# Paired expert weight loads in the MoE stream: ring homes, load semaphores and DRAM layout

A Trainium2 kernel in raw Bass, reviewed for correctness before it was run.

## The reference

~~~python
import jax, jax.numpy as jnp
from jax import lax
import numpy as np
D_MODEL = 1024
BATCH = 1
SEQ = 256
DEPTH = 2
GRID_W = 64
CTX_LEN = 256
HEAD_DIM = 64
A_HEADS = 8
A_KV_HEADS = 2
A_GROUP = A_HEADS // A_KV_HEADS
B_HEADS = 4
C_GROUPS = 4
C_GROUP_DIM = 64
C_WIDTH = C_GROUPS * C_GROUP_DIM
POOL_WINDOWS = (2, 4, 8, 16)
NA_WIN_ROWS = 8
NA_WIN_COLS = 16
Q_BLOCK = 128
ROPE_THETA = 10000.0
AXIS_ROPE_DIM = HEAD_DIM // 2
N_BRANCHES = 3
D_FF = 2816
N_EXPERTS = 8
TOP_K = 2
D_FF_EXPERT = 3584
N_DENSE_LAYERS = (DEPTH + 1) // 2
N_MOE_LAYERS = DEPTH // 2
EPS = 1e-6
A_Q = A_HEADS * HEAD_DIM
A_KV = A_KV_HEADS * HEAD_DIM
B_W = B_HEADS * HEAD_DIM
IN_SPLITS = (A_Q, A_KV, A_KV, B_W, B_W, B_W, C_WIDTH, N_BRANCHES * D_MODEL)
IN_COLS = sum(IN_SPLITS)
kernel_name = "hybrid_parallel_gqa_natten_pool_moe_diffusion"
def rms_norm(x, g):
    xf = x.astype(jnp.float32)
    y = xf * lax.rsqrt(jnp.mean(xf * xf, axis=-1, keepdims=True) + EPS)
    return (y * g.astype(jnp.float32)).astype(x.dtype)
def modulate(h, shift, scale):
    return h * (1 + scale) + shift
def axial_rope_tables(n_tok):
    t = jnp.arange(n_tok, dtype=jnp.int32)
    pos = jnp.stack([t // GRID_W, t % GRID_W], axis=-1).astype(jnp.float32)
    inv_freq = ROPE_THETA ** (-jnp.arange(0, AXIS_ROPE_DIM, 2, dtype=jnp.float32) / AXIS_ROPE_DIM)
    ang = pos[:, :, None] * inv_freq[None, None, :]
    return jnp.cos(ang), jnp.sin(ang)
def apply_axial_rope(x, cos, sin):
    B, S, H, _ = x.shape
    xr = x.reshape(B, S, H, 2, 2, AXIS_ROPE_DIM // 2).astype(jnp.float32)
    x1, x2 = xr[..., 0, :], xr[..., 1, :]
    cs = cos[None, :, None]
    sn = sin[None, :, None]
    out = jnp.stack([x1 * cs - x2 * sn, x2 * cs + x1 * sn], axis=-2)
    return out.reshape(x.shape).astype(x.dtype)
def gqa_core(q, k, v):
    s = jnp.einsum('bqkgd,bnkd->bkgqn', q, k).astype(jnp.float32) * (HEAD_DIM ** -0.5)
    p = jax.nn.softmax(s, axis=-1).astype(v.dtype)
    return jnp.einsum('bkgqn,bnkd->bqkgd', p, v)
def gqa_axial_attention(q_x, k_x, v_x, q_c, k_c, v_c, cos, sin):
    B, S = q_x.shape[:2]
    q_x = apply_axial_rope(q_x, cos, sin)
    k_x = apply_axial_rope(k_x, cos, sin)
    k_all = jnp.concatenate([k_c, k_x], axis=1)
    v_all = jnp.concatenate([v_c, v_x], axis=1)
    qb = q_x.reshape(B, S // Q_BLOCK, Q_BLOCK, A_KV_HEADS, A_GROUP, HEAD_DIM).transpose(1, 0, 2, 3, 4, 5)
    o = lax.map(lambda qblk: gqa_core(qblk, k_all, v_all), qb)
    o_x = o.transpose(1, 0, 2, 3, 4, 5).reshape(B, S, A_Q)
    o_c = None
    if q_c is not None:
        L = q_c.shape[1]
        o_c = gqa_core(q_c.reshape(B, L, A_KV_HEADS, A_GROUP, HEAD_DIM), k_c, v_c).reshape(B, L, A_Q)
    return o_x, o_c
def neighbourhood_attention(q_x, k_x, v_x, q_c, k_c, v_c, rel_bias):
    B, S = q_x.shape[:2]
    rows = S // GRID_W
    wr = min(NA_WIN_ROWS, rows)
    n_win = wr * NA_WIN_COLS
    qg = q_x.reshape(B, rows, GRID_W, B_HEADS, HEAD_DIM)
    kg = k_x.reshape(B, rows, GRID_W, B_HEADS, HEAD_DIM)
    vg = v_x.reshape(B, rows, GRID_W, B_HEADS, HEAD_DIM)
    col = np.arange(GRID_W)
    col_start = np.clip(col - NA_WIN_COLS // 2, 0, GRID_W - NA_WIN_COLS)
    col_idx = col_start[:, None] + np.arange(NA_WIN_COLS)[None, :]
    dc_idx = col_idx - col[:, None] + (NA_WIN_COLS - 1)
    bias_c = rel_bias[:, :, dc_idx]
    scale = HEAD_DIM ** -0.5
    def one_row(r):
        rs = jnp.clip(r - wr // 2, 0, rows - wr)
        k_rows = lax.dynamic_slice_in_dim(kg, rs, wr, axis=1)
        v_rows = lax.dynamic_slice_in_dim(vg, rs, wr, axis=1)
        k_win = k_rows[:, :, col_idx]
        v_win = v_rows[:, :, col_idx]
        q_row = lax.dynamic_index_in_dim(qg, r, axis=1, keepdims=False)
        dr_idx = rs + jnp.arange(wr) - r + (NA_WIN_ROWS - 1)
        bias = jnp.take(bias_c, dr_idx, axis=1).transpose(0, 2, 1, 3)
        s_win = jnp.einsum('bjhd,brjchd->bhjrc', q_row, k_win).astype(jnp.float32) * scale
        s_win = (s_win + bias[None].astype(jnp.float32)).reshape(B, B_HEADS, GRID_W, n_win)
        s_ctx = jnp.einsum('bjhd,blhd->bhjl', q_row, k_c).astype(jnp.float32) * scale
        p = jax.nn.softmax(jnp.concatenate([s_win, s_ctx], axis=-1), axis=-1).astype(v_x.dtype)
        p_win = p[..., :n_win].reshape(B, B_HEADS, GRID_W, wr, NA_WIN_COLS)
        p_ctx = p[..., n_win:]
        o = jnp.einsum('bhjrc,brjchd->bjhd', p_win, v_win) + jnp.einsum('bhjl,blhd->bjhd', p_ctx, v_c)
        return o.reshape(B, GRID_W, B_W)
    o = lax.map(one_row, jnp.arange(rows))
    o_x = o.transpose(1, 0, 2, 3).reshape(B, S, B_W)
    o_c = None
    if q_c is not None:
        L = q_c.shape[1]
        o_c = gqa_core(q_c[:, :, :, None, :], k_c, v_c).reshape(B, L, B_W)
    return o_x, o_c
def pool_mixer(u, w, scale):
    B, N, _ = u.shape
    ug = u.reshape(B, N, C_GROUPS, C_GROUP_DIM)
    csum = jnp.cumsum(ug.astype(jnp.float32), axis=1)
    csum = jnp.concatenate([jnp.zeros((B, 1, C_GROUPS, C_GROUP_DIM), jnp.float32), csum], axis=1)
    t = np.arange(N)[:, None]
    win = np.array(POOL_WINDOWS)[None, :]
    lo = np.clip(t - win // 2, 0, N)
    hi = np.clip(t - win // 2 + win, 0, N)
    g = np.arange(C_GROUPS)[None, :]
    cnt = (hi - lo).astype(np.float32)[None, :, :, None]
    mean = (csum[:, hi, g] - csum[:, lo, g]) / cnt
    d = (mean - ug.astype(jnp.float32)).astype(u.dtype)
    y = jnp.einsum('bngc,gcd->bngd', d, w)
    return y.reshape(B, N, C_WIDTH) * scale
def branch_merge(y_a, y_b, y_c, gates, w_pa, w_pb, w_pc, w_out):
    g_a, g_b, g_c = jnp.split(gates, N_BRANCHES, axis=-1)
    m = (jax.nn.sigmoid(g_a) * (y_a @ w_pa) + jax.nn.sigmoid(g_b) * (y_b @ w_pb)
         + jax.nn.sigmoid(g_c) * (y_c @ w_pc))
    return m @ w_out
def token_mixers(px, pc, q_g, k_g, rel_bias, pool_w, pool_scale, w_pa, w_pb, w_pc, w_out, cos, sin, want_ctx):
    offs = np.cumsum(IN_SPLITS)[:-1].tolist()
    aq, ak, av, bq, bk, bv, cu, gates = jnp.split(px, offs, axis=-1)
    caq, cak, cav, cbq, cbk, cbv, ccu, cgates = jnp.split(pc, offs, axis=-1)
    def heads(t, h):
        return t.reshape(t.shape[0], t.shape[1], h, HEAD_DIM)
    qa = rms_norm(heads(aq, A_HEADS), q_g)
    ka = rms_norm(heads(ak, A_KV_HEADS), k_g)
    cka = rms_norm(heads(cak, A_KV_HEADS), k_g)
    cqa = rms_norm(heads(caq, A_HEADS), q_g) if want_ctx else None
    y_a, cy_a = gqa_axial_attention(qa, ka, heads(av, A_KV_HEADS), cqa, cka, heads(cav, A_KV_HEADS), cos, sin)
    cqb = heads(cbq, B_HEADS) if want_ctx else None
    y_b, cy_b = neighbourhood_attention(heads(bq, B_HEADS), heads(bk, B_HEADS), heads(bv, B_HEADS),
                                        cqb, heads(cbk, B_HEADS), heads(cbv, B_HEADS), rel_bias)
    y_c = pool_mixer(cu, pool_w, pool_scale)
    out_x = branch_merge(y_a, y_b, y_c, gates, w_pa, w_pb, w_pc, w_out)
    out_c = None
    if want_ctx:
        cy_c = pool_mixer(ccu, pool_w, pool_scale)
        out_c = branch_merge(cy_a, cy_b, cy_c, cgates, w_pa, w_pb, w_pc, w_out)
    return out_x, out_c
def swiglu(h, w1, w3, w2):
    return (jax.nn.silu(h @ w1) * (h @ w3)) @ w2
def moe_swiglu(h, router_w, router_b, w1, w3, w2):
    logits = (h @ router_w).astype(jnp.float32) + router_b.astype(jnp.float32)
    top_val, top_idx = lax.top_k(logits, TOP_K)
    top_p = jax.nn.softmax(top_val, axis=-1)
    combine = jnp.sum(jax.nn.one_hot(top_idx, N_EXPERTS, dtype=jnp.float32) * top_p[..., None], axis=-2)
    out = jnp.zeros_like(h)
    for e in range(N_EXPERTS):
        out = out + combine[..., e:e + 1].astype(h.dtype) * swiglu(h, w1[e], w3[e], w2[e])
    return out
def setup_inputs(seed: int = 0) -> dict:
    key = jax.random.key(seed)
    ks = jax.random.split(key, 32)
    f32 = jnp.float32
    D = D_MODEL
    def nrm(k, shape, scale):
        return jax.random.normal(k, shape, f32) * scale
    return {
        "x": nrm(ks[0], (BATCH, SEQ, D), 1.0),
        "c": nrm(ks[1], (BATCH, D), 1.0),
        "ctx": nrm(ks[2], (BATCH, CTX_LEN, D), 1.0),
        "c_ctx": nrm(ks[3], (D,), 1.0),
        "w_mod": nrm(ks[4], (DEPTH, D, 6 * D), 0.5 * D ** -0.5),
        "b_mod": nrm(ks[5], (DEPTH, 6 * D), 0.02),
        "norm1_g": 1.0 + nrm(ks[6], (DEPTH, D), 0.02),
        "norm2_g": 1.0 + nrm(ks[7], (DEPTH, D), 0.02),
        "w_in": nrm(ks[8], (DEPTH, D, IN_COLS), D ** -0.5),
        "q_norm_g": 1.0 + nrm(ks[9], (DEPTH, HEAD_DIM), 0.02),
        "k_norm_g": 1.0 + nrm(ks[10], (DEPTH, HEAD_DIM), 0.02),
        "na_rel_bias": nrm(ks[11], (DEPTH, B_HEADS, 2 * NA_WIN_ROWS - 1, 2 * NA_WIN_COLS - 1), 0.5),
        "pool_w": nrm(ks[12], (DEPTH, C_GROUPS, C_GROUP_DIM, C_GROUP_DIM), C_GROUP_DIM ** -0.5),
        "pool_scale": 1.0 + nrm(ks[13], (DEPTH, C_WIDTH), 0.1),
        "w_branch_a": nrm(ks[14], (DEPTH, A_Q, D), A_Q ** -0.5),
        "w_branch_b": nrm(ks[15], (DEPTH, B_W, D), B_W ** -0.5),
        "w_branch_c": nrm(ks[16], (DEPTH, C_WIDTH, D), C_WIDTH ** -0.5),
        "w_out": nrm(ks[17], (DEPTH, D, D), D ** -0.5),
        "ffn_w1": nrm(ks[18], (N_DENSE_LAYERS, D, D_FF), D ** -0.5),
        "ffn_w3": nrm(ks[19], (N_DENSE_LAYERS, D, D_FF), D ** -0.5),
        "ffn_w2": nrm(ks[20], (N_DENSE_LAYERS, D_FF, D), D_FF ** -0.5),
        "router_w": nrm(ks[21], (N_MOE_LAYERS, D, N_EXPERTS), D ** -0.5),
        "router_b": nrm(ks[22], (N_MOE_LAYERS, N_EXPERTS), 0.01),
        "moe_w1": nrm(ks[23], (N_MOE_LAYERS, N_EXPERTS, D, D_FF_EXPERT), D ** -0.5),
        "moe_w3": nrm(ks[24], (N_MOE_LAYERS, N_EXPERTS, D, D_FF_EXPERT), D ** -0.5),
        "moe_w2": nrm(ks[25], (N_MOE_LAYERS, N_EXPERTS, D_FF_EXPERT, D), D_FF_EXPERT ** -0.5),
        "final_g": 1.0 + nrm(ks[26], (D,), 0.02),
    }
def reference(x, c, ctx, c_ctx, w_mod, b_mod, norm1_g, norm2_g, w_in, q_norm_g, k_norm_g, na_rel_bias,
              pool_w, pool_scale, w_branch_a, w_branch_b, w_branch_c, w_out, ffn_w1, ffn_w3, ffn_w2,
              router_w, router_b, moe_w1, moe_w3, moe_w2, final_g):
    S = x.shape[1]
    L = ctx.shape[1]
    cos, sin = axial_rope_tables(S)
    xc = ctx
    silu_c = jax.nn.silu(c)
    silu_cc = jax.nn.silu(c_ctx)
    for layer in range(DEPTH):
        want_ctx = layer < DEPTH - 1
        mod = silu_c @ w_mod[layer] + b_mod[layer]
        cmod = silu_cc @ w_mod[layer] + b_mod[layer]
        sh1, sc1, g1, sh2, sc2, g2 = jnp.split(mod[:, None, :], 6, axis=-1)
        csh1, csc1, cg1, csh2, csc2, cg2 = jnp.split(cmod, 6, axis=-1)
        hx = modulate(rms_norm(x, norm1_g[layer]), sh1, sc1)
        hc = modulate(rms_norm(xc, norm1_g[layer]), csh1, csc1)
        mx, mc = token_mixers(hx @ w_in[layer], hc @ w_in[layer], q_norm_g[layer], k_norm_g[layer],
                              na_rel_bias[layer], pool_w[layer], pool_scale[layer], w_branch_a[layer],
                              w_branch_b[layer], w_branch_c[layer], w_out[layer], cos, sin, want_ctx)
        x = x + g1 * mx
        hx = modulate(rms_norm(x, norm2_g[layer]), sh2, sc2)
        if want_ctx:
            xc = xc + cg1 * mc
            hc = modulate(rms_norm(xc, norm2_g[layer]), csh2, csc2)
            h_all = jnp.concatenate([hc, hx], axis=1)
        else:
            h_all = hx
        if layer % 2 == 0:
            i = layer // 2
            f = swiglu(h_all, ffn_w1[i], ffn_w3[i], ffn_w2[i])
        else:
            i = layer // 2
            f = moe_swiglu(h_all, router_w[i], router_b[i], moe_w1[i], moe_w3[i], moe_w2[i])
        if want_ctx:
            xc = xc + cg2 * f[:, :L]
            fx = f[:, L:]
        else:
            fx = f
        x = x + g2 * fx
    return rms_norm(x, final_g)
_drawn_inputs = setup_inputs
def setup_inputs(seed=0):
    import zlib
    import numpy as np
    out = dict(_drawn_inputs(seed))
    spreads = {}
    factors = {'norm1_g': 7.039,
     'norm2_g': 3.814,
     'q_norm_g': 8.0,
     'k_norm_g': 8.0,
     'na_rel_bias': 5.724,
     'router_b': 4.63,
     'final_g': 2.79}
    for name, (base, spread) in spreads.items():
        noise = np.random.default_rng([zlib.crc32(name.encode()), seed]).standard_normal(out[name].shape)
        drawn = base * np.exp(spread * noise) if base else spread * noise
        out[name] = __import__('jax').numpy.asarray(drawn.astype(out[name].dtype))
    for name, factor in factors.items():
        out[name] = (out[name] * factor).astype(out[name].dtype)
    return out
~~~

## The kernel before

This version passed the check below.

Parts that the change does not touch are left out, as marked.

~~~python
from contextlib import ExitStack
import numpy as np
import concourse.bass as bass
from concourse import mybir
F32 = mybir.dt.float32
F32R = mybir.dt.float32r
I32 = mybir.dt.int32
ALU = mybir.AluOpType
ACT = mybir.ActivationFunctionType
AX = mybir.AxisListType.X
P = 128
D = 1024
DC = D // P
S = 256
T = 2 * S
CTX, LAT = 0, 1
DEPTH = 2
HD = 64
GRID_W = 64
KEY_TILES = T // P
F_DENSE = 2816
FC = F_DENSE // P
PART_CHUNKS = (8, 8, 6)
N_EXPERTS = 8
F_EXPERT = 3584
GROUPS = F_EXPERT // 512
SLOTS = 96
PASSES = -(-S // SLOTS)
EPS = 1e-6
SLAB = 2048
RING = 3
MOE_RING = 16
OVER_RING = 14
BANKS = 5
MASKED = -1e30
CONST_COLS = {}
# ... lines 37 to 42 left out
N_CONST = _at
N_FIRST_CONST = CONST_COLS["perm"][0]
VEC_COLS = {}
# ... lines 46 to 53 left out
N_VEC = _at
W_IN_Q = (0, 1)
W_IN_KV, W_IN_BQ, W_IN_BK, W_IN_BV, W_IN_U, W_IN_GATE = 2, 3, 4, 5, 6, 7
MOD_PAIRS = 24
MOD_AT_START = range(4)
START_PAIRS = (0, 2, 1, 3)
# ... lines 60 to 68 left out
MOD_FIRST = 4
# ... lines 70 to 75 left out
OUT_OF_RING = [mod_beside(0, _s) for _s in range(len(attention_steps(0))) if _s % 3 == 1 and mod_beside(0, _s)]
MOD_GROUPS = 5
ROW_SLABS = [(part, i) for part in range(MOD_GROUPS, 12) for i in range(4)]
ROW_STREAMS = [2 if part <= 7 else 1 for part, _ in ROW_SLABS]
def row_sums(r):
    return 2 * sum(ROW_STREAMS[:r])
ROW_LOADS = {4: 3, 7: 1, 9: 1, 11: 1, 13: 1, 14: 1, 15: 1, 16: 1, 17: 1, 19: 1, 21: 1, 23: 1, 25: 2, 26: 2, 27: 2,
             28: 2, 29: 1, 30: 3, 32: 2}
assert sum(ROW_LOADS.values()) == len(ROW_SLABS)
LAST_BLOCKS = {(0, 2): [("out", 0, _j, _m) for _j in (2, 3) for _m in range(2)],
               (1, 1): [("down", 2, _j, _m) for _j in (2, 3) for _m in range(2)]}
IN_ORDER = [(0, 1, 2, 3, 4, 5, 6), (W_IN_BK, W_IN_KV, 0, 1, W_IN_BQ, W_IN_BV, W_IN_U)]
# ... lines 88 to 194 left out
SLABS, FILLS = schedule()
SPLITS = {k: n for n, k in enumerate(k for k in SLABS if is_split(k))}
OWN_PLACE = {("w1", 0, 0): 2, ("in", 1, W_IN_BK): 3, ("w3", 0, 0): 4, ("in", 1, W_IN_KV): 4}
IN_TURN = [k for k in SPLITS if k not in OWN_PLACE]
SPLIT_PLACE = {**{k: n % 2 for n, k in enumerate(IN_TURN)}, **OWN_PLACE}
def place_before(key):
    if key in OWN_PLACE or IN_TURN.index(key) < 2:
        return None
    return IN_TURN[IN_TURN.index(key) - 2]
SHARED = [("in", 0, 0), ("in", 0, 1), ("out", 0, 3), ("w2", 2, 3)]
SHARED += [("in", 1, s) for s in (1, W_IN_BQ, W_IN_BV, W_IN_U, *range(W_IN_GATE, 19))]
SHARED += [(kind, 1, j) for kind in ("proj", "out") for j in range(4)]
SHARED.sort(key=SPLITS.get)
def last_fill(slab):
    kind = slab[0]
    if kind == "in":
        _, layer, s = slab
        if s >= W_IN_GATE:
# ... lines 213 to 215 left out
        return ("in", layer, (("q", 1), ("q", 3), ("av", 1), ("bq", 1), bk, ("bv", 1), ("u", 1))[s])
    if kind == "proj":
        return ("proj", slab[1], slab[2], 2, 1)
    if kind == "out":
        last = ("out", slab[1], slab[2], 1)
    elif kind in ("w1", "w3"):
        last = slab + (1,)
    else:
        last = ("down", slab[1], slab[2], 1)
    return last if last in FILLS else last + (LAT,)
EXPERT_SLABS = []
for _g in range(GROUPS):
    EXPERT_SLABS += [("up", _g, _i) for _i in range(4)]
    if _g:
        EXPERT_SLABS += [("down", _g - 1, _i) for _i in range(2)]
EXPERT_SLABS += [("down", GROUPS - 1, _i) for _i in range(2)]
EXPERT_AT = {k: n for n, k in enumerate(EXPERT_SLABS)}
N_EXPERT_SLABS = len(EXPERT_SLABS)
ROUNDS = N_EXPERT_SLABS // OVER_RING
assert ROUNDS * OVER_RING == N_EXPERT_SLABS
STREAM_ROUNDS = N_EXPERTS * N_EXPERT_SLABS // MOE_RING
assert STREAM_ROUNDS * MOE_RING == N_EXPERTS * N_EXPERT_SLABS
STEPS = N_EXPERTS * GROUPS
STREAM = []
for _n in range(STEPS):
    STREAM += [("up", _n, _i) for _i in range(4)]
    if _n:
        STREAM += [("down", _n - 1, _i) for _i in range(2)]
STREAM += [("down", STEPS - 1, _i) for _i in range(2)]
STREAM_AT = {k: n for n, k in enumerate(STREAM)}
assert len(STREAM) == N_EXPERTS * N_EXPERT_SLABS
SCATTER_AT, GATHER_AT = 2, 5
PHASES = DC // 2
HALF_PHASES = PHASES // 2
RANK_AT = (0, 5, 1, 2, 6, 3, 4, 7)
WIDE = 5
SLOTS_AT = [SLOTS if rank < WIDE else 64 for rank in RANK_AT]
assert PASSES * SLOTS >= S + SLOTS - min(SLOTS_AT)
GATHERS = ((0,), (1, 2), (4, 3), (5, 6), (7,))
PLACE_AT = (0, 1, 2, 1, 0, 1, 2, 0)
GATHER_OF = {e: n for n, experts in enumerate(GATHERS) for e in experts}
GATHERED_BEFORE = N_EXPERTS - len(GATHERS)
def groups_at(e):
    return SLOTS_AT[e] // 32
def next_gather(e):
    n = GATHER_OF[e] + 1
    return n if e == max(GATHERS[n - 1]) and n < len(GATHERS) else None
def build(nc, a):
    with ExitStack() as ctx:
        base = -(-nc.sbuf_base // 32) * 32
        def at(name, kb, shape, dt=F32):
            return nc.alloc_sbuf_tensor_at(name, shape, dt, offset=base + -(-int(kb * 1024) // 32) * 32)
        def sem(name):
            return ctx.enter_context(nc.semaphore(name))
        def psum(name, shape):
            return ctx.enter_context(nc.psum_tensor(name, shape, F32))
        ring = [at(f"slab{i}", 8 * i, [P, DC, 256]) for i in range(RING)]
        w_hi = [at(f"w_hi{i}", kb, [P, DC, 256], F32R) for i, kb in enumerate((24, 32, 64, 148, 168))]
        w_lo = [at(f"w_lo{i}", kb, [P, DC, 256], F32R) for i, kb in enumerate((40, 48, 56, 156, 176))]
# ... lines 275 to 277 left out
        Y = at("Y", 56, [P, DC, T])
        Y_LO = at("Y_LO", 56, [P, DC, T], F32R)
        Y_HI = at("Y_HI", 168, [P, DC, T], F32R)
        BK = at("BK", 72, [P, 2, T])
        V = at("V", 76, [P, KEY_TILES, 384])
        U = at("U", 82, [P, KEY_TILES, 256])
        BQ = at("BQ", 86, [P, 2, T])
        QK = at("QK", 90, [P, 5, T])
        M = at("M", 164, [P, 2, T])
        M_HI = at("M_HI", 72, [P, DC, T], F32R)
        M_LO = at("M_LO", 148, [P, DC, T], F32R)
        GATE = at("GATE", 88, [P, 6, T])
        HID_HI = at("HID_HI", 56, [P, 8, T], F32R)
        HID_LO = at("HID_LO", 72, [P, 8, T], F32R)
        HID = at("HID", 88, [P, 4, T])
        SILU = at("SILU", 96, [P, 2, T])
        H_LO = at("H_LO", 100, [P, DC, T], F32R)
        XT = at("XT", 116, [P, DC, T])
        H_HI = at("H_HI", 132, [P, DC, T], F32R)
        BIAS = at("BIAS", 148, [P, 2, 4, S])
        POOL = at("POOL", 156, [P, 2, 4, S])
        PR = at("PR", 164, [P, 2, 2, T])
        PT = at("PT", 172, [P, 4, 4, S])
        QK_SQ = at("QK_SQ", 164, [P, 4, T])
        Q_SUMS = at("Q_SUMS", 172, [P, T])
        K_TOK = at("K_TOK", 184, [P, KEY_TILES, P])
        K_TOK_SQ = at("K_TOK_SQ", 186, [P, KEY_TILES, P])
        SQ_SUM, SQ = ({k: at(f"{n}{k[0]}{k[1]}", kb_ if k in ((0, 2), (1, 1)) else late if k == (1, 2) else kb, [P, T])
                       for k in ((0, 1), (0, 2), (1, 1), (1, 2))}
                      for n, kb, kb_, late in (("SQ_SUM", 176, 96, 168), ("SQ", 180, 98, 170)))
        TMP = at("TMP", 184, [P, 2, T])
        DT = at("DT", 164, [P, 2, T])
        H_FIRST = at("H_FIRST", 168, [P, 4, T])
        H_NEW = at("H_NEW", 88, [P, 4, T])
        PW = at("PW", 188, [P, 2, P])
        LOGITS = at("LOGITS", 184, [P, S])
        COND_ROW = at("COND_ROW", 164, [P, 2, D])
        row_slab = [at(f"row_slab{i}", kb, [P, 2, D]) for i, kb in enumerate((172, 180, 148))]
        CONST = at("CONST", 189, [P, N_CONST])
        VEC = at("VEC", 195, [P, N_VEC])
        kb = 195 + N_VEC * 4 / 1024
        small = {}
        for name, n in (("cond", 34 * DC), ("modrow", 512), ("mod0", 96), ("mod1", 96), ("scale1", 2 * DC), ("scale2", 2 * DC),
                        ("rms", 4), ("rrms", 4), ("qks", 32), ("qkr", 32), ("k_sums", 8), ("k_rms", 8), ("k_rrms", 8),
                        ("gq8", 1), ("router", 32 * DC), ("router_bias", N_EXPERTS),
                        ("sqrt", 1), ("mx", 48), ("nm", 48), ("rs", 48), ("ri", 48), ("t1", S)):
            kb = -(-kb * 1024 // 32) * 32 / 1024
            small[name] = at(f"s_{name}", kb, [P, n])
            kb += n * 4 / 1024
        assert kb <= 207, kb
        late_kb = [56, 64, 88, 96, 104] + [8 * ((len(SLABS) + i) % RING) for i in range(RING)] + [24, 32, 40, 48, 72, 80, 141, 173]
        moe_slab = [at(f"moe_slab{i}", kb_, [P, 2, 1024]) for i, kb_ in enumerate(late_kb)]
        assert len(moe_slab) == MOE_RING
        HTOK_HI = at("HTOK_HI", 152, [P, 2, D], F32R)
        HTOK_LO = at("HTOK_LO", 116, [P, DC, T], F32R)
        HE = at("HE", 132, [P, 3, DC, SLOTS])
        SE = at("SE", 160, [P, 2, 384])
        GT = at("GT", 163, [P, 2, 384])
        GE = at("GE", 166, [P, 2, 3, P])
        YTOK_HI = at("YTOK_HI", 112, [SLOTS, D], F32R)
        YTOK_LO = at("YTOK_LO", 169, [SLOTS, D], F32R)
        YLAST = at("YLAST", 182.5, [SLOTS, 256])
        YMOVED = at("YMOVED", 182.5, [64, 512])
        SLOT_W = at("SLOT_W", 184.75, [SLOTS, 2])
        ONEHOT = at("ONEHOT", 181, [P, 2, 2, SLOTS], F32R)
        WEIGHTED = at("WEIGHTED", 188, [P, 2, SLOTS])
        SCATTER = at("SCATTER", 187, [SLOTS, S], F32R)
        R1 = at("R1", 183, [P, 2, 8])
        CMP = at("CMP", 183.25, [P, 2, 8, 8])
        CMP2 = at("CMP2", 149, [P, 2, 8, 8])
        RANK, SEL, EX, POS1 = (at(n, 149.5 + i / 8, [P, 2, 8]) for i, n in enumerate(
            ("RANK", "SEL", "EX", "POS1")))
        W, POS = (at(n, 150 + i / 8, [P, 2, N_EXPERTS + 1]) for i, n in enumerate(("W", "POS")))
        PERM, MIXED = at("PERM", 185, [P, 8, 8]), at("MIXED", 185.25, [P, 2, 8, 8])
        KEY, PLACED, ORDERF, COUNT_AT = (at(n, 186 + i / 16, [P, 8]) for i, n in enumerate(
            ("KEY", "PLACED", "ORDERF", "COUNT_AT")))
        ORDER = at("ORDER", 186.25, [P, 8], I32)
        W_AT, POS_AT, POS_OVER = (at(n, 186.5 + i / 8, [P, 2, N_EXPERTS + 1]) for i, n in enumerate(
            ("W_AT", "POS_AT", "POS_OVER")))
        RM, RSUM, RINV = (at(n, 150.5 + i / 8, [P, 2]) for i, n in enumerate(("RM", "RSUM", "RINV")))
        COUNT = at("COUNT", 151, [P, 8], I32)
        COUNTF = at("COUNTF", 151.125, [P, 8])
        MAXF = at("MAXF", 151.25, [P, 1])
        MAXI = at("MAXI", 151.375, [P, 1], I32)
        OUT = at("OUT", 132, [P, DC, S])
        SQF = at("SQF", 0, [P, DC, S])
        RMSF, RINVF = at("RMSF", 8, [P, S]), at("RINVF", 9, [P, S])
# ... lines 365 to 371 left out
        MOD = [small["mod0"], small["mod1"]]
# ... lines 373 to 400 left out
        L = range(DEPTH)
# ... lines 402 to 458 left out
        def wait_parts(eng, key):
            eng.wait_ge(lo_pool, SPLITS[key] + 1)
            if key in SHARED:
                eng.wait_ge(lo_dve, SHARED.index(key) + 1)
        def low_part(eng, engine, key, lo_col, hi_col, done):
            n, at = SPLITS[key], SLABS[key]
            eng.wait_ge(hi_ready, n + 1)
            eng.wait_ge(slab_in[at % RING], 16 * (at // RING + 1))
            raw, hi, lo = (t[:].rearrange("p k n -> p (k n)")[:, lo_col:hi_col]
                           for t in (ring[at % RING], w_hi[SPLIT_PLACE[key]], w_lo[SPLIT_PLACE[key]]))
            engine.tensor_tensor(lo, raw, hi.bitcast(F32), ALU.subtract).then_inc(done, 1)
        def dve_cols(key):
            return slab_size(key) // 2 if key in SHARED else 0
        def slab_size(key):
            return PART_CHUNKS[key[1]] * 256 if key[0] == "w2" else SLAB
        LOW_BY_DVE = (0, 3, 4)
        LOW_BY_POOL = (1, 2, 5, 6, 7)
        def wait_first_h_low(eng, c):
            if c in LOW_BY_DVE:
                eng.wait_ge(h_lo_dve[0, 1], LOW_BY_DVE.index(c) + 1)
            else:
                eng.wait_ge(h_lo_ready, LOW_BY_POOL.index(c) + 1)
        def wait_h_low(eng, key, c, s):
            eng.wait_ge(h_lo_dve[key], DC * s + c + 1)
        def stream_cols(s):
            return slice(S * s, S * s + S)
        def x_range(layer):
            return (0, T) if layer == 0 else (S, T)
        def root_col(layer, j, g, stream):
            tiles, first = (4, 2 * stream) if layer == 0 else (2, 0)
            return 2 * (j * tiles + first) + g
        def streams_of(layer):
            return (CTX, LAT) if layer == 0 else (LAT,)
        def lat_col(layer):
            return S if layer == 0 else 0
        def wait_expert_slab(eng, k, i):
            eng.wait_ge(moe_in[k % OVER_RING], i * (16 * ROUNDS) + 16 * (STREAM_ROUNDS - N_EXPERTS * ROUNDS + k // OVER_RING + 1))
        def wait_stream_slab(eng, k):
            eng.wait_ge(moe_in[k % MOE_RING], 16 * (k // MOE_RING + 1))
        def wait_slab_used(eng, k, i):
            eng.wait_ge(slab_used, i * N_EXPERT_SLABS + k + 1)
        up = [bank[0], bank[1]]
        down = [bank[2], bank[3]]
        gath = [bank[4], turned[0]]
        wt_bank = pv_bank
        last_gath = gath + [up[1], turned[1]]
        scatter_banks = gath + [turned[1], gath[0]]
        pair_gath = gath + [turned[1], wt_bank]
        first_gath = gath + down
        LAST_CHUNKS = (6, 7)
        def most_tokens(eng):
            eng.wait_ge(counts_ready, 2)
            return eng.value_load(MAXI[0:1, 0:1], min_val=0, max_val=S + SLOTS)
        def overflow_steps(eng, most, body, skip, final):
            with eng.If(most > SLOTS):
                eng.wait_ge(out_done, 16 * DC // 2)
                with eng.Fori(0, N_EXPERTS) as e:
                    count = eng.value_load(COUNT[0:1, bass.ds(e, 1)], min_val=0, max_val=S + SLOTS)
                    for again in range(1, PASSES):
                        i = e * (PASSES - 1) + (N_EXPERTS + again - 1)
                        with eng.If(count > SLOTS * again):
                            body(e, i, again)
                            eng.wait_ge(x_added, i * 4 + 4)
                            eng.sem_inc(step_over, 1)
                        with eng.Else():
                            skip()
# ... lines 525 to 527 left out
        def _(sp):
            def slab_source(key):
                kind = key[0]
                if kind == "mod":
                    return a["w_mod"][key[1]]
                if kind == "in":
                    return a["w_in"][key[1] * 19 + key[2]]
                if kind == "proj":
                    return a["w_proj"][key[1] * 4 + key[2]]
                if kind == "out":
                    return a["w_out"][key[1] * 4 + key[2]]
                _, part, i = key
                if kind in ("w1", "w3"):
                    return a["ffn_" + kind][sum(PART_CHUNKS[:part]) // 2 + i]
                return a[f"ffn_w2_{part}"][i]
            def load_slab(n, key):
# ... lines 544 to 549 left out
                dst = ring[n % RING].rearrange("p k n -> p (k n)")[:, 0:slab_size(key)]
                sp.dma_start(dst, slab_source(key)).then_inc(slab_in[n % RING], 16)
            order = list(SLABS)
            def start_mod(i):
# ... lines 554 to 556 left out
            def side_load(i):
# ... lines 558 to 562 left out
                for m in range(2):
                    sp.dma_start(side_slab[2 * (n % 2) + m][:].rearrange("p k n -> p (k n)"), a["w_mod"][2 * i + m])\
                        .then_inc(side_in[n % 2], 16)
            ffn_at = SLABS["w1", 0, 0]
            row_at = iter(range(len(ROW_SLABS)))
            def row_loads(n):
# ... lines 569 to 586 left out
            for n in range(2, len(order)):
                if n == RING:
                    sp.dma_start(CONST[:, N_FIRST_CONST:N_CONST], a["consts"][:, N_FIRST_CONST:N_CONST])\
                        .then_inc(rest_of_consts_in, 16)
                if order[n] == ("in", 1, W_IN_BV):
                    wait_full(sp, last_fill(("in", 1, W_IN_BK)))
                    sp.dma_start(POOL[:].rearrange("p a g n -> p (a g n)"), a["pool_mat"]).then_inc(pool_in[1], 16)
                    sp.dma_start(BIAS[:].rearrange("p a h n -> p (a h n)"), a["rel_bias"][1]).then_inc(bias_in[1], 16)
                load_slab(n, order[n])
                if n >= ffn_at:
                    row_loads(n - ffn_at)
                if order[n][0] == "mod" and order[n][1] % 2 == 0:
                    i = order[n][1] // 2
                    if i == MOD_FIRST + 2:
                        side_load(i - 1)
                        side_load(i + 1)
                    elif i > MOD_FIRST + 2 and i + 1 in OUT_OF_RING:
                        side_load(i + 1)
            def expert_load(k, e):
                kind, g, i = EXPERT_SLABS[k]
                if kind == "up":
                    src, row, n = a["moe_up"], (4 * g + i) * P, GROUPS * 4 * P
                else:
                    src, row, n = a["moe_w2"], (2 * g + i) * P, GROUPS * 2 * P
                sp.dma_start(moe_slab[k % OVER_RING][:].rearrange("p k n -> p (k n)"),
                             src[bass.ds(e * n + row, P), :]).then_inc(moe_in[k % OVER_RING], 16)
            def expert_head(e):
                for k in range(OVER_RING):
                    expert_load(k, e)
            def expert_rest(e, i):
                for k in range(OVER_RING, N_EXPERT_SLABS):
                    wait_slab_used(sp, k - OVER_RING, i)
                    expert_load(k, e)
            def expert_at(p):
                sp.wait_ge(order_ready, 1)
                return sp.value_load(ORDER[0:1, p:p + 1], min_val=0, max_val=N_EXPERTS - 1)
            expert_of = {}
            def stream_load(k):
                kind, n, i = STREAM[k]
                p, g = divmod(n, GROUPS)
                src, each = (a["moe_up"], 4) if kind == "up" else (a["moe_w2"], 2)
                row = (each * g + i) * P
                if p:
                    if p not in expert_of:
                        expert_of[p] = expert_at(p)
                    rows = src[bass.ds(expert_of[p] * (GROUPS * each * P) + row, P), :]
                else:
                    rows = src[row:row + P, :]
                sp.dma_start(moe_slab[k % MOE_RING][:].rearrange("p k n -> p (k n)"), rows)\
                    .then_inc(moe_in[k % MOE_RING], 16)
            wait_taken(sp, ("proj", 1, 3, 2, 1))
            for k in range(5):
                stream_load(k)
            for k in range(RING):
                wait_parts(sp, ("out", 1, 4 - RING + k))
                stream_load(5 + k)
            wait_full(sp, ("out", 1, 3, 1))
            for k in range(5 + RING, MOE_RING):
                stream_load(k)
            for k in range(MOE_RING, len(STREAM)):
                sp.wait_ge(slab_used, k - MOE_RING + 1)
                stream_load(k)
            def overflow(e, i, again):
                expert = sp.value_load(ORDER[0:1, bass.ds(e, 1)], min_val=0, max_val=N_EXPERTS - 1)
                expert_head(expert)
                expert_rest(expert, i)
            def final(again):
                for c in (0, 6, 2, 4):
                    if c in LAST_CHUNKS:
                        sp.wait_ge(out_pool, 2 * again + 2)
                    else:
                        sp.wait_ge(out_ready, 6 * again + c + 2)
                    sp.dma_start(a["out"][:, S * c:S * (c + 2)], OUT[:, c:c + 2, :].rearrange("p k n -> p (k n)"))\
                        .then_inc(out_done, 16)
                if again:
                    sp.wait_ge(out_done, 16 * DC)
            most = most_tokens(sp)
            final(0)
            overflow_steps(sp, most, overflow, lambda: [sp.sem_inc(s, 16 * ROUNDS) for s in moe_in[0:OVER_RING]], final)
            sp.wait_ge(out_done, 16 * DC // 2)
        @block.gpsimd
# ... lines 668 to 723 left out
        def _(pe):
# ... lines 725 to 731 left out
            def slab(key):
# ... lines 733 to 735 left out
                n = SLABS[key]
                pe.wait_ge(slab_in[n % RING], 16 * (n // RING + 1))
                return (ring[n % RING],)
            mm = nc.tensor.matmul
            def piece(parts, *at):
                return [t[at] for t in parts]
            def products(out, lhs, rhs, start, stop):
# ... lines 743 to 746 left out
                return mm(out, lhs[1], rhs[0], start=False, stop=stop)
            def split_chain(out, pairs):
                last = len(pairs) - 1
                for k, (lhs, rhs) in enumerate(pairs):
                    ins = products(out, lhs, rhs, k == 0, k == last)
                return ins
            def chain(out, pairs):
                last = len(pairs) - 1
                for k, (lhs, rhs) in enumerate(pairs):
# ... lines 756 to 790 left out
            BESIDE_GATHER = 2
# ... lines 792 to 845 left out
            def second_in_proj():
                ALL = slice(None)
# ... lines 848 to 883 left out
            def first_in_proj():
                layer = 0
                lo, hi = x_range(layer)
                ALL = slice(None)
# ... lines 888 to 927 left out
                for s in range(2):
                    pe.wait_ge(lo_dve, SHARED.index(keys[s]) + 1)
                    for k in range(4, DC):
                        if s == 0:
# ... lines 932 to 1085 left out
            BRANCH_CHUNKS = (range(0, 4), range(4, 6), range(6, 8))
# ... lines 1087 to 1281 left out
            def up_slab(i, w, he, rows, groups=3):
                for kk in range(2):
# ... lines 1284 to 1286 left out
                    ins = token_groups(up, [HE[:, he, k, 32 * t:32 * t + 32] for t in range(groups)], w[:, kk, :],
                                        k == 0, k == DC - 1)
                ins.then_inc(slab_used, 1)
            def down_slab(n, i, w, made, groups=3):
                g = n % GROUPS
                pe.wait_ge(ge_ready, made)
                for kk in range(2):
# ... lines 1294 to 1298 left out
                    else:
                        ins = narrow_column_groups(down[0], rows, w[:, kk, :], first, last)
                ins.then_inc(slab_used, 1)
            def wait_tokens_out(e, n, groups=3):
                need = (1, 1, 2, 3) if groups == 3 else (1, 2, 2, 3)
# ... lines 1304 to 1359 left out
            def expert(e, i, again):
# ... lines 1361 to 1370 left out
                for g in range(GROUPS):
                    rows = HALF_PHASES * (i - GATHERED_BEFORE) if g == 0 else None
                    if g:
                        pe.wait_ge(gt_ready, i * GROUPS + g)
                    for half in range(2):
                        up_slab(half, slab_of(("up", g, half)), 0, rows)
# ... lines 1377 to 1428 left out
        def _(act):
            af = nc.scalar.activation
            hi_of = iter(SPLITS)
            def high_part():
                key = next(hi_of)
                act.wait_ge(slab_in[SLABS[key] % RING], 16 * (SLABS[key] // RING + 1))
                if place_before(key):
                    wait_full(act, last_fill(place_before(key)))
# ... lines 1437 to 1603 left out
            def attention(layer):
# ... lines 1605 to 1621 left out
                def turned_copy(n):
                    p, t = steps[n]
                    for g in range(2):
# ... lines 1625 to 1630 left out
                        else:
                            dst = PT[:, (2 * p + g) % 4, 0:2, :]
                            src = turned[g][:].rearrange("p (t n) -> p t n", t=2)
                        af(dst, src, ACT.Copy).then_inc(turned_out[layer], 1)
                def result(p):
                    branch, j, stream = pairs[p]
                    chunk = j if branch == "A" else 4 + j
                    col = lat_col(layer) if stream == LAT else 0
                    act.wait_ge(pv_full[layer], p + 1)
                    af(Y[:, chunk, col:col + S], pv_bank[:, 0:S], ACT.Copy).then_inc(y_ready[layer], 1)
                def ended(n):
                    return last_step(layer, n) if n >= 0 else None
# ... lines 1643 to 1737 left out
            def narrow_silu(n):
                af(SE[:, n % 2, 0:256].rearrange("p (b n) -> p b n", b=2),
                   up[0][:].rearrange("p (b w n) -> p b w n", b=2, w=2)[:, :, 0, :], ACT.Silu).then_inc(se_ready, 1)
            def silu(n):
                af(SE[:, n % 2, 0:256].rearrange("p (b n) -> p b n", b=2),
                   up[0][:].rearrange("p (b w n) -> p b w n", b=2, w=2)[:, :, 0, :], ACT.Silu)
                af(SE[:, n % 2, 256:384], up[1][:, 0:P], ACT.Silu).then_inc(se_ready, 1)
            def token_high_parts(e):
                weight = SLOT_W[:, e % 2:e % 2 + 1]
# ... lines 1747 to 1775 left out
            def stream():
                for n in range(STEPS):
                    e, g = divmod(n, GROUPS)
                    gather = next_gather(e) if g == GATHER_AT else None
                    if gather:
                        for j in range(0, PHASES, 2):
                            gathered_out(PHASES * gather + j + 1, j, PLACE_AT[GATHERS[gather][0]], len(GATHERS[gather]), pair_gath[j])
                    act.wait_ge(slab_used, STREAM_AT["up", n, 3] + 1)
                    (silu if groups_at(e) == 3 else narrow_silu)(n)
                    if e and g == 0:
                        act.wait_ge(slab_used, STREAM_AT["down", n - 1, 1] + 1)
                        (token_high_parts if groups_at(e - 1) == 3 else narrow_token_high_parts)(e - 1)
                act.wait_ge(slab_used, STREAM_AT["down", STEPS - 1, 1] + 1)
                (last_token_high_parts if groups_at(N_EXPERTS - 1) == 3 else
                 lambda: narrow_token_high_parts(N_EXPERTS - 1))()
            def expert(e, i, again):
                for j in range(0, PHASES, 2):
                    gathered_out(PHASES * (i - GATHERED_BEFORE) + j + 1, j, 0, 1, gath[0])
                for g in range(GROUPS):
                    wait_slab_used(act, EXPERT_AT["up", g, 3], i)
                    silu(g)
                wait_slab_used(act, N_EXPERT_SLABS - 1, i)
# ... lines 1798 to 1862 left out
            def final(again):
# ... lines 1864 to 1867 left out
                act.wait_ge(stat_ready, again + 1)
                af(RMSF[:], up[0][:, 0:S], ACT.Sqrt, scale=1.0 / D, bias=eps).then_inc(final_rms, 1)
                for c in LAST_CHUNKS:
                    af(OUT[:, c, :], XT[:, c, S:T], ACT.Copy, scale=VEC[:, lo + c:lo + c + 1]).then_inc(final_rms, 1)
# ... lines 1872 to 1876 left out
        def _(dve):
# ... lines 1878 to 1883 left out
            def mod(i):
# ... lines 1885 to 1887 left out
                wait_full(dve, key)
                v.tensor_copy(small["modrow"][:, row:row + 256], acc(key)[:, 0:256]).then_inc(freed(key), 1)
            def turned_mod(g):
                key = ("turned_mod", g)
# ... lines 1892 to 2215 left out
            def merge(layer):
# ... lines 2217 to 2228 left out
                for j in range(4):
# ... lines 2230 to 2232 left out
                    for b in range(3):
                        for m in range(2):
# ... lines 2235 to 2239 left out
                            if b == 0:
                                if j:
                                    dve.wait_ge(m_lo_ready[layer], 2 * (j - 1) + m + 1)
                                v.tensor_tensor(dst, g, acc(key)[:, 0:nq], ALU.mult).then_inc(freed(key), 1)
                            else:
                                link(v.tensor_tensor(TMP[:, m, 0:nq], g, acc(key)[:, 0:nq], ALU.mult))
                                wait_taken(dve, ("proj", layer, j, b - 1, m))
                                v.tensor_tensor(dst, dst, TMP[:, m, 0:nq], ALU.add).then_inc(freed(key), 1)
                    def m_low():
                        for m in range(2):
# ... lines 2250 to 2268 left out
            def mod_rows(n):
                for _ in range(n):
# ... lines 2271 to 2281 left out
                    if streams == 2:
                        if k:
                            dve.wait_ge(rows_made, k - 1)
                        v.scalar_tensor_tensor(COND_ROW[:, 0, :], w, 1.0, COND_ROW[:, 1, :], ALU.mult, ALU.mult,
                                               accum_out=MOD[layer][:, col + 1:col + 2]).then_inc(rows_made, 1)
                        dve.wait_ge(rows_made, k + 1)
                    v.scalar_tensor_tensor(w, w, 1.0, turned_pair[:], ALU.mult, ALU.mult,
                                           accum_out=MOD[layer][:, col:col + 1]).then_inc(rows_made, 1)
                    if m == 0:
                        continue
# ... lines 2292 to 2503 left out
            def stream():
                for n in range(STEPS):
# ... lines 2506 to 2524 left out
                    if e and g == 0:
                        dve.wait_ge(slab_used, STREAM_AT["down", n - 1, 1] + 1)
                        (token_low_parts if groups_at(e - 1) == 3 else narrow_token_low_parts)(e - 1)
                dve.wait_ge(slab_used, STREAM_AT["down", STEPS - 1, 1] + 1)
                (token_low_parts if groups_at(N_EXPERTS - 1) == 3 else narrow_token_low_parts)(N_EXPERTS - 1, True)
                for n in range(1, 4):
# ... lines 2531 to 2587 left out
def constants():
# ... lines 2589 to 2622 left out
    for g, w in enumerate((2, 4, 8, 16)):
        for out in range(S):
            lo, hi = max(out - w // 2, 0), min(out - w // 2 + w, S)
            pool[lo:hi, g, out] = 1.0 / (hi - lo)
            pool[out, g, out] -= 1.0
    pool = pool.reshape(2, P, 4 * S).transpose(1, 0, 2).reshape(P, -1)
    return c, np.ascontiguousarray(pool)
def slabs(w):
    k, n = w.shape
    w = w.reshape(k // P, P, n // 256, 256).transpose(2, 1, 0, 3)
    return np.ascontiguousarray(w).reshape(n // 256, P, k // P * 256)
def by_chunk(x):
    return x.reshape(-1, P).T
_ORDER = ["w_mod", "w_mod_rows", "cond_row", "w_in", "w_proj", "w_out", "ffn_w1", "ffn_w3", "ffn_w2_0", "ffn_w2_1", "ffn_w2_2", "moe_up",
          "moe_w2", "xt", "vecs", "consts", "pool_mat", "pool_w", "rel_bias"]
def layout(x, c, ctx, c_ctx, w_mod, b_mod, norm1_g, norm2_g, w_in, q_norm_g, k_norm_g, na_rel_bias, pool_w,
           pool_scale, w_branch_a, w_branch_b, w_branch_c, w_out, ffn_w1, ffn_w3, ffn_w2, router_w, router_b,
           moe_w1, moe_w3, moe_w2, final_g):
    a = {}
    heads = np.array([h for j in range(4) for h in (j, 4 + j)])
    cols = (heads[:, None] * HD + np.arange(HD)).reshape(-1)
    w_in = np.concatenate([w_in[:, :, cols], w_in[:, :, 512:]], axis=2)
    a["w_mod"] = np.concatenate([slabs(w) for w in w_mod])[:4 * MOD_GROUPS]
    rows = np.concatenate([w.T for w in w_mod]).reshape(-1, 2, P, D).transpose(0, 2, 1, 3)
    a["w_mod_rows"] = np.ascontiguousarray(rows[4 * MOD_GROUPS:]).reshape(-1, P, SLAB)
    a["cond_row"] = np.ascontiguousarray(np.broadcast_to(
        np.concatenate([c[0], c_ctx]).reshape(1, 2 * D), (P, 2 * D)))
    a["w_in"] = np.concatenate([slabs(w) for w in w_in])
    proj = np.concatenate([w_branch_a[:, cols], w_branch_b, w_branch_c], axis=1)
    a["w_proj"] = np.concatenate([slabs(w) for w in proj])
    a["w_out"] = np.concatenate([slabs(w) for w in w_out])
    a["ffn_w1"], a["ffn_w3"] = slabs(ffn_w1[0]), slabs(ffn_w3[0])
    f0 = 0
    for part, n in enumerate(PART_CHUNKS):
        a[f"ffn_w2_{part}"] = slabs(ffn_w2[0, P * f0:P * (f0 + n)])
        f0 += n
    w = np.stack([moe_w1[0], moe_w3[0]]).reshape(2, N_EXPERTS, 4, 2, P, GROUPS, 4, P)
    a["moe_up"] = np.ascontiguousarray(w.transpose(1, 5, 2, 4, 3, 6, 0, 7)).reshape(-1, SLAB)
    w = moe_w2[0].reshape(N_EXPERTS, GROUPS, 4, 2, 2, 32, D).transpose(0, 1, 3, 2, 5, 4, 6)
    a["moe_w2"] = np.ascontiguousarray(w).reshape(-1, SLAB)
    xt = np.concatenate([ctx[0], x[0]], axis=0).T.reshape(DC, P, T).transpose(1, 0, 2)
    a["xt"] = np.ascontiguousarray(xt).reshape(P, DC * T)
    vecs = np.zeros((P, N_VEC), np.float32)
    def put(name, value):
        lo, hi = VEC_COLS[name]
        vecs[:, lo:hi] = value
    for l in range(DEPTH):
        put(("bmod", l), by_chunk(b_mod[l]))
        put(("g1", l), by_chunk(norm1_g[l]))
        put(("g2", l), by_chunk(norm2_g[l]))
        put(("gq", l), np.concatenate([q_norm_g[l]] * 2)[:, None])
        put(("gk", l), np.concatenate([k_norm_g[l]] * 2)[:, None])
        put(("pscale", l), by_chunk(pool_scale[l]))
    put("final", by_chunk(final_g))
    put("cond", np.stack([by_chunk(c[0]), by_chunk(c_ctx)], -1).reshape(P, 2 * DC))
    put("rw", router_w[0].reshape(DC, P, N_EXPERTS).transpose(1, 0, 2).reshape(P, -1))
    put("rb", router_b[0][None, :])
    a["vecs"] = vecs
    a["consts"], a["pool_mat"] = constants()
    pw = np.zeros((DEPTH, 2, HD, 2, 2, HD), np.float32)
    for g in range(4):
        pw[:, g % 2, :, g // 2, g % 2, :] = pool_w[:, g]
    a["pool_w"] = pw.reshape(DEPTH, P, 2 * P)
    t = np.arange(S)
    dr = t[None, :] // GRID_W - t[:, None] // GRID_W + 7
    dc = np.clip(t[None, :] % GRID_W - t[:, None] % GRID_W + 15, 0, 30)
    a["rel_bias"] = np.ascontiguousarray(
        na_rel_bias[:, :, dr, dc].reshape(DEPTH, 4, 2, P, S).transpose(0, 3, 2, 1, 4)).reshape(DEPTH, P, -1)
    return a
def kernel(**inputs):
# ... lines 2693 to 2697 left out
    for name in _ORDER:
        arr = arrays[name]
        aps[name] = nc.dram_tensor(f"in_{name}", arr.shape, mybir.dt.from_np(arr.dtype), kind="ExternalInput").ap()
    aps["out"] = nc.dram_tensor("out_t", (P, DC * S), F32, kind="ExternalOutput").ap()
    build(nc, aps)
    r = run_bass_kernel_spmd(nc, [{f"in_{n}": arrays[n] for n in _ORDER}], core_ids=[0])
    out = np.asarray(r.results[0]["out_t"]).reshape(P, DC, S)
    return np.ascontiguousarray(out.transpose(2, 1, 0)).reshape(1, S, D)
~~~

## The change

The stream of expert weight slabs through a ring of sixteen 8 KiB homes is regrouped, so that from the second lap on two neighbouring slabs arrive in one 2 MiB DMA wherever their homes adjoin in SBUF. The DRAM arrays `moe_up` and `moe_w2` are laid out again, so that the two slabs of a pair lie side by side in each row. A table `SLAB_IN` names, for each slab, the semaphore and count that announce it. Semaphores that pairing leaves behind are raised to the common total before the overflow path, which still loads single slabs.

~~~diff
--- before.py
+++ after.py
@@ -243,8 +243,23 @@
         STREAM += [("down", _n - 1, _i) for _i in range(2)]
 STREAM += [("down", STEPS - 1, _i) for _i in range(2)]
 STREAM_AT = {k: n for n, k in enumerate(STREAM)}
 assert len(STREAM) == N_EXPERTS * N_EXPERT_SLABS
+SINGLE_HOMES = (4, 5, 14, 15)
+LOADS = [(k, 1) for k in range(MOE_RING)]
+for _k in range(MOE_RING, len(STREAM), 2):
+    if _k % MOE_RING in SINGLE_HOMES:
+        LOADS += [(_k, 1), (_k + 1, 1)]
+    else:
+        LOADS.append((_k, 2))
+HOME_COUNT = [0] * MOE_RING
+SLAB_IN = {}
+for _k, _n in LOADS:
+    HOME_COUNT[_k % MOE_RING] += 16
+    for _i in range(_n):
+        SLAB_IN[_k + _i] = (_k % MOE_RING, HOME_COUNT[_k % MOE_RING])
+LEVELLED = {h: 16 * STREAM_ROUNDS - n for h, n in enumerate(HOME_COUNT) if n < 16 * STREAM_ROUNDS}
+assert (len(STREAM) - 1) % MOE_RING in SINGLE_HOMES
 SCATTER_AT, GATHER_AT = 2, 5
 PHASES = DC // 2
 HALF_PHASES = PHASES // 2
 RANK_AT = (0, 5, 1, 2, 6, 3, 4, 7)
@@ -324,10 +339,14 @@
             kb = -(-kb * 1024 // 32) * 32 / 1024
             small[name] = at(f"s_{name}", kb, [P, n])
             kb += n * 4 / 1024
         assert kb <= 207, kb
-        late_kb = [56, 64, 88, 96, 104] + [8 * ((len(SLABS) + i) % RING) for i in range(RING)] + [24, 32, 40, 48, 72, 80, 141, 173]
-        moe_slab = [at(f"moe_slab{i}", kb_, [P, 2, 1024]) for i, kb_ in enumerate(late_kb)]
+        late_kb = [56, 64, 88, 96, 104, 16, 0, 8, 24, 32, 40, 48, 72, 80, 141, 173]
+        moe_pair = {i: at(f"moe_pair{i}", late_kb[i], [P, 4, 1024]) for i in range(0, MOE_RING, 2)
+                    if late_kb[i + 1] == late_kb[i] + 8}
+        assert [i for i in range(MOE_RING) if i - i % 2 not in moe_pair] == list(SINGLE_HOMES)
+        moe_slab = [at(f"moe_slab{i}", kb_, [P, 2, 1024])[:] if i in SINGLE_HOMES else
+                    moe_pair[i - i % 2][:, 2 * (i % 2):2 * (i % 2) + 2, :] for i, kb_ in enumerate(late_kb)]
         assert len(moe_slab) == MOE_RING
         HTOK_HI = at("HTOK_HI", 152, [P, 2, D], F32R)
         HTOK_LO = at("HTOK_LO", 116, [P, DC, T], F32R)
         HE = at("HE", 132, [P, 3, DC, SLOTS])
@@ -493,9 +512,10 @@
             return S if layer == 0 else 0
         def wait_expert_slab(eng, k, i):
             eng.wait_ge(moe_in[k % OVER_RING], i * (16 * ROUNDS) + 16 * (STREAM_ROUNDS - N_EXPERTS * ROUNDS + k // OVER_RING + 1))
         def wait_stream_slab(eng, k):
-            eng.wait_ge(moe_in[k % MOE_RING], 16 * (k // MOE_RING + 1))
+            home, count = SLAB_IN[k]
+            eng.wait_ge(moe_in[home], count)
         def wait_slab_used(eng, k, i):
             eng.wait_ge(slab_used, i * N_EXPERT_SLABS + k + 1)
         up = [bank[0], bank[1]]
         down = [bank[2], bank[3]]
@@ -604,13 +624,14 @@
                         side_load(i + 1)
             def expert_load(k, e):
                 kind, g, i = EXPERT_SLABS[k]
                 if kind == "up":
-                    src, row, n = a["moe_up"], (4 * g + i) * P, GROUPS * 4 * P
+                    src, row, n = a["moe_up"], (2 * g + i // 2) * P, GROUPS * 2 * P
                 else:
-                    src, row, n = a["moe_w2"], (2 * g + i) * P, GROUPS * 2 * P
+                    src, row, n = a["moe_w2"], g * P, GROUPS * P
                 sp.dma_start(moe_slab[k % OVER_RING][:].rearrange("p k n -> p (k n)"),
-                             src[bass.ds(e * n + row, P), :]).then_inc(moe_in[k % OVER_RING], 16)
+                             src[bass.ds(e * n + row, P), SLAB * (i % 2):SLAB * (i % 2) + SLAB])\
+                    .then_inc(moe_in[k % OVER_RING], 16)
             def expert_head(e):
                 for k in range(OVER_RING):
                     expert_load(k, e)
             def expert_rest(e, i):
@@ -620,33 +641,37 @@
             def expert_at(p):
                 sp.wait_ge(order_ready, 1)
                 return sp.value_load(ORDER[0:1, p:p + 1], min_val=0, max_val=N_EXPERTS - 1)
             expert_of = {}
-            def stream_load(k):
+            def stream_load(k, slabs=1):
                 kind, n, i = STREAM[k]
                 p, g = divmod(n, GROUPS)
-                src, each = (a["moe_up"], 4) if kind == "up" else (a["moe_w2"], 2)
-                row = (each * g + i) * P
+                src, pairs = (a["moe_up"], 2) if kind == "up" else (a["moe_w2"], 1)
+                row, col = (pairs * g + i // 2) * P, SLAB * (i % 2)
                 if p:
                     if p not in expert_of:
                         expert_of[p] = expert_at(p)
-                    rows = src[bass.ds(expert_of[p] * (GROUPS * each * P) + row, P), :]
+                    rows = src[bass.ds(expert_of[p] * (GROUPS * pairs * P) + row, P), col:col + SLAB * slabs]
                 else:
-                    rows = src[row:row + P, :]
-                sp.dma_start(moe_slab[k % MOE_RING][:].rearrange("p k n -> p (k n)"), rows)\
-                    .then_inc(moe_in[k % MOE_RING], 16)
+                    rows = src[row:row + P, col:col + SLAB * slabs]
+                home = k % MOE_RING
+                dst = (moe_pair if slabs == 2 else moe_slab)[home]
+                sp.dma_start(dst[:].rearrange("p k n -> p (k n)"), rows).then_inc(moe_in[home], 16)
             wait_taken(sp, ("proj", 1, 3, 2, 1))
             for k in range(5):
                 stream_load(k)
             for k in range(RING):
                 wait_parts(sp, ("out", 1, 4 - RING + k))
-                stream_load(5 + k)
+                stream_load(late_kb.index(8 * ((len(SLABS) + k) % RING)))
             wait_full(sp, ("out", 1, 3, 1))
             for k in range(5 + RING, MOE_RING):
                 stream_load(k)
-            for k in range(MOE_RING, len(STREAM)):
-                sp.wait_ge(slab_used, k - MOE_RING + 1)
-                stream_load(k)
+            for k, slabs in LOADS[MOE_RING:]:
+                sp.wait_ge(slab_used, k + slabs - MOE_RING)
+                if k == len(STREAM) - 2:
+                    for home in LEVELLED:
+                        sp.sem_inc(moe_in[home], LEVELLED[home])
+                stream_load(k, slabs)
             def overflow(e, i, again):
                 expert = sp.value_load(ORDER[0:1, bass.ds(e, 1)], min_val=0, max_val=N_EXPERTS - 1)
                 expert_head(expert)
                 expert_rest(expert, i)
@@ -2655,12 +2680,12 @@
     f0 = 0
     for part, n in enumerate(PART_CHUNKS):
         a[f"ffn_w2_{part}"] = slabs(ffn_w2[0, P * f0:P * (f0 + n)])
         f0 += n
-    w = np.stack([moe_w1[0], moe_w3[0]]).reshape(2, N_EXPERTS, 4, 2, P, GROUPS, 4, P)
-    a["moe_up"] = np.ascontiguousarray(w.transpose(1, 5, 2, 4, 3, 6, 0, 7)).reshape(-1, SLAB)
-    w = moe_w2[0].reshape(N_EXPERTS, GROUPS, 4, 2, 2, 32, D).transpose(0, 1, 3, 2, 5, 4, 6)
-    a["moe_w2"] = np.ascontiguousarray(w).reshape(-1, SLAB)
+    w = np.stack([moe_w1[0], moe_w3[0]]).reshape(2, N_EXPERTS, 2, 2, 2, P, GROUPS, 4, P)
+    a["moe_up"] = np.ascontiguousarray(w.transpose(1, 6, 2, 5, 3, 4, 7, 0, 8)).reshape(-1, 2 * SLAB)
+    w = moe_w2[0].reshape(N_EXPERTS, GROUPS, 4, 2, 2, 32, D).transpose(0, 1, 2, 5, 3, 4, 6)
+    a["moe_w2"] = np.ascontiguousarray(w).reshape(-1, 2 * SLAB)
     xt = np.concatenate([ctx[0], x[0]], axis=0).T.reshape(DC, P, T).transpose(1, 0, 2)
     a["xt"] = np.ascontiguousarray(xt).reshape(P, DC * T)
     vecs = np.zeros((P, N_VEC), np.float32)
     def put(name, value):
~~~

## The check

The check is the build for the chip, then a run in the instruction-level simulator with its race detector on. The run must end, and the outputs must be finite and agree with the reference within bounds. The ways it can end:

A. it passes
B. a data race: two accesses to the same memory (SBUF, PSUM or DRAM) that nothing orders, a PSUM bank conflict among them
C. a semaphore race: a wait that different increments can meet, or an increment or clear that is not ordered with a wait and can change what the wait sees
D. deadlock or hang: instructions wait on each other for ever, whether the build finds the cycle, the simulator stops, or the run times out
E. NaN or inf turns up in an output or on the way
F. wrong values: finite, but they differ from the reference by more than the check allows
G. a read of memory that was never written or still holds another tile's data, or an access out of bounds
H. the build refuses the kernel: no space, an operand or instruction that the hardware rules do not allow, or a check of the builder such as low-precision accumulation
I. the chip stops the program with an error

## The review, before the run

**Pair boundaries.** STREAM has 4 + 55·6 + 2 = 336 entries, and every step starts at an even index. An even `k` is therefore always up 0, up 2 or down 0, and `k + 1` is its partner. `col = SLAB * (i % 2)` is 0 for each pair, so `col:col + 2 * SLAB` is the whole 4096-wide row.

**Homes.** `late_kb` gives the adjoining pairs (56,64), (88,96), (0,8), (24,32), (40,48) and (72,80). Homes 4, 5, 14 and 15 stay single, and the assertion on `SINGLE_HOMES` holds. A `[P, 4, 1024]` fp32 tile is 16 KiB and covers exactly the two old homes. The set of addresses is the old one, so no new neighbour is overwritten.

**First lap.** The three ring homes are loaded through `late_kb.index(8 * ((len(SLABS) + k) % RING))`. The values 16, 0 and 8 each occur once, at 5, 6 and 7. Whatever `len(SLABS) % 3` is, each home loads once, after the `wait_parts` of the slab that held that address. Slab 5 may be issued after 6 or 7, which costs only time.

**Reuse of homes.** `sp.wait_ge(slab_used, k + slabs - MOE_RING)` gives `k - 14` for a pair, so slabs `k-16` and `k-15` have both been read. For a single it gives `k - 15`, as before. For k=16 the wait is 2. PE had already met `moe_in[1] >= 16` for slab 1, so the pair's write to 64–72 KiB is also ordered after the first-lap DMA there.

**Deadlock.** PE reaches slab `k` with only earlier slabs, and releasing `k-15` needs nothing later. `expert_at` still first waits at k=40, after slabs 0–39 have been issued. No cycle arises.

**Load counts.** An even paired home counts 16 on the first lap and 20·16 more, which is 336. A single home also counts 336. Odd paired homes 1, 3, 7, 9, 11 and 13 stop at 16. Slabs 16 and 17 both wait for `moe_in[0] >= 32`, which only the completed pair meets. One DMA at a time is in flight per home, so partial completions cannot mix.

**Levelling, the place that deserves the least trust.** `LEVELLED` is 320 for the six odd homes. The increment is issued at k=334, which occurs in LOADS because 334 % 16 = 14 is a single home. By then SP has seen `slab_used >= 319`, and the only stream waits on those semaphores were for slabs 1–13, so no old wait can be met by the increment. The first overflow wait is i=8: 8·48 + 16·(21 − 24 + 1) = 352 = 336 + 16. That needs the levelled total plus the new DMA. `sem_inc` with 48 already exists in the skip path. An immediate of 320 is larger, and its limit is not shown.

**DRAM layout, up.** The new axes are (which, E, half, i%2, kk, P, G, 4, P), transposed to E, G, half, P, i%2, kk, 4, which, P. The row is `(2g + i//2) * P` plus `expert * 14P`, and the column half is `i % 2`. Inside a slab the order kk, block, which, column is unchanged.

**DRAM layout, down.** Transposing to E, G, 4, 32, i, kk, D makes the row `g * P` plus `expert * 7P`, with i then kk along the columns. `expert_load` uses the same arithmetic with `bass.ds(e * n + row, P)`.

**Views.** `moe_slab` entries are now APs. `w[:, kk, :]`, `[:]` and `rearrange` on APs match uses elsewhere in the kernel, such as integer indexing after `rearrange`. Reads through half-views address the bytes the pair DMA wrote.

**End of kernel.** SQF at 0 and RMSF at 8 overlap homes 6 and 7, last used by slabs 326 and 327. Final normalisation depends on slab 335, and PE runs in order, so those reads are over.

**Names and numerics.** The local `slabs` shadows the layout function only inside the SP block, which never calls it. Weight values and accumulation order are unchanged.

A 88%, B 2%, C 3%, D 1%, E 0.5%, F 2%, G 1%, H 2%, I 0.5%.

Forecast: A.

## The result

The version passed the check. It also gave the right result on a Trainium2 chip.

## Which parts matter

Each of these was run through the same check:

- the change without its part at lines 624 to 636 (from `def stream_load(k):`) of the kernel before: was refused by the build ("AssertionError: in_.size() = 524288, out.size() = 262144 in_.shape = (128, 4096), out.shape = (128, 2048) /   line 2726, in kernel: build(nc, aps) /   line 547, in build: @block.sync")
- the change without its part at lines 646 to 2662 (from `for k in range(MOE_RING, len(STREAM)):`) of the kernel before: was refused by the build ("IndexError: slice (Some(2048), Some(4096), None) for dimension 1 is out of range [0, 2048] for [28672, 2048] /   line 2724, in kernel: build(nc, aps) /   line 547, in build: @block.sync")

## Why

Five things had to agree: load shape and DRAM layout, reuse of homes, announcement of slabs, the first-lap homes and, if the overflow path is taken, the final semaphore totals.

**Layout and loads.** The two runs with a part left out decide this place. With the old `stream_load` kept, the first load reads the whole new row, and the build reports `in_.shape = (128, 4096), out.shape = (128, 2048)`. With the old loop and old layout kept, slab 1 has `i % 2 == 1`, so its columns start at 2048, and the build finds only `[28672, 2048]`. The final code agrees with itself. `moe_up` is now E, G, half, P by i % 2, kk, 4, which, P. Its row is `(pairs * g + i // 2) * P` and its column `SLAB * (i % 2)`. The order inside a slab is the old one. A layout of the same shape with two axes swapped would have built and given finite wrong values (not run).

**Reuse of homes.** A pair starting at `k` overwrites the homes of slabs `k - 16` and `k - 15`. `sp.wait_ge(slab_used, k + slabs - MOE_RING)` waits for `k - 14`, so both have been read. With the old `k - MOE_RING + 1`, the DMA could have overwritten slab `k - 15` while it was still in use (not run). The stricter wait makes no cycle: slab `k - 15` comes before `k` in STREAM, and its release needs no load from `k` on.

**Announcement.** `SLAB_IN` gives both slabs of a pair the even home's semaphore and count; slabs 16 and 17 both wait for `moe_in[0]` at 32. The next load counted there is slab 32, whose pair waits for `slab_used` at 18, after both have been read. No two DMAs of one stream home are therefore in flight together. Had the odd slab kept its own semaphore, its second-lap wait for 32 would never have been met, because that semaphore stays at 16 until the end (not run).

**First lap.** Homes 5 to 7 now have fixed addresses 16, 0 and 8. `late_kb.index(8 * ((len(SLABS) + k) % RING))` still picks the home whose old slab the preceding `wait_parts` covers. Keeping `5 + k` would have been right only if `len(SLABS) % 3` is 2; the text that would settle that is left out above.

**Levelling.** Even paired homes and single homes end at 16 · 21 = 336. Odd paired homes end at 16, and `LEVELLED` adds 320. SP issues this at k = 334, after `slab_used` has reached 319, so every first-lap wait on those semaphores is long past. The first overflow wait, at i = 8, is 384 − 32 = 352, which is 336 plus one DMA. Done at the start, the increment could have met the wait for slab 1 before its data landed. Left out, an overflow wait for 352 on an odd home would never be met. Neither was run.

**What is not settled.** No run shows whether `most > SLOTS` held, so the overflow path, for which the levelling exists, may not have executed. The runs with a part left out stop at the build and say nothing about the semaphore orderings. Those rest on the code, on the full pass and on the chip result.

## On a chip

The DMA page of the Trainium skill says that a load's semaphore collects the completions of up to 16 engines that finish independently, and that two loads in flight on one semaphore can meet a wait early. By the code, each stream home has only one load in flight, and the Trainium2 run gave the right result. That run does not show whether the overflow loads were taken there.

## The review in hindsight

The forecast was right. The deciding steps were the counts: `k - 14` for a pair against the two slabs it overwrites, one semaphore for both halves, and, should the overflow path be taken, 336 + 16 = 352 for its first wait after levelling. The axis-by-axis check of the new layout covered the part that the two build refusals show to be tightly coupled.

One reason is wrong, though its conclusion holds. The review says k=334 "occurs in LOADS because 334 % 16 = 14 is a single home". `range(MOE_RING, len(STREAM), 2)` visits 334 in any case and appends either `(334, 1)` or `(334, 2)`, so the test `k == len(STREAM) - 2` would fire either way.

The open doubt about an increment of 320 is closed as far as the build goes, since the build accepted it. The review did not remark that the levelling is needed only if the overflow path is taken.

## What to carry to other kernels

When several loads are merged into one, recount three things together: the release wait must cover every buffer overwritten, every reader must be ordered after the full count on the semaphore the merged load raises, and later code that assumes equal totals must still find them. The DMA page of the Trainium skill gives the reason to check also that no second load on that semaphore can start before the first is consumed. Change the DRAM layout and the address arithmetic as one piece: here either half alone was refused by the build over shapes. A run that passes does not by itself show that a conditional path was executed.
